# A change to a kernel

A Trainium2 kernel in raw Bass. Each change is traced through the code before it is run; then its result is given, and at the end why.

## The inputs

From the reference program:

~~~python
D_MODEL = 1024
BATCH = 1
SEQ = 256
DEPTH = 2
CHUNK = 64
Q_BLOCK = 128
RMS_EPS = 1e-6
LN_EPS = 1e-5
ROPE_THETA = 500000.0
ROPE_FRACTION = 4
DIFF_HEADS = D_MODEL // 256
DIFF_HEAD_DIM = 64
DIFF_WIDTH = DIFF_HEADS * 2 * DIFF_HEAD_DIM
CONV_CHANNELS = D_MODEL - DIFF_WIDTH
CONV_WIDTH = 31
SSM_CHANNELS = D_MODEL // 4
SSM_GROUP = 16
SSM_GROUPS = SSM_CHANNELS // SSM_GROUP
SSM_STATE = 64
DT_MIN = 1e-3
DT_MAX = 1e-1
MLA_V_DIM = 128
MLA_HEADS = (D_MODEL - SSM_CHANNELS) // MLA_V_DIM
MLA_NOPE_DIM = 128
MLA_ROPE_DIM = 64
MLA_Q_RANK = D_MODEL // 4
MLA_KV_RANK = D_MODEL // 8
MLA_ROPE_THETA = 10000.0
D_FF = -(-8 * D_MODEL // (3 * 256)) * 256
EVEN_IN = 3 * DIFF_WIDTH + 2 * CONV_CHANNELS
ODD_IN = SSM_CHANNELS + MLA_Q_RANK + MLA_KV_RANK + MLA_ROPE_DIM
GRID_W = 64
CTX_LEN = 256
HEAD_DIM = 64
NA_HEADS = 8
NA_WIN_H = 8
NA_WIN_W = 16
GQA_Q_HEADS = 8
GQA_KV_HEADS = 2
GQA_REP = GQA_Q_HEADS // GQA_KV_HEADS
NA_WIDTH = NA_HEADS * HEAD_DIM
EPS = 1e-6
def setup_inputs(seed=0):
    out = dict(first_inputs(seed))
    for name, value in second_inputs(seed + 1).items():
        if name != "x":
            out[name + "_2"] = value
    return out
def setup_inputs(seed=0):
    import zlib
    import numpy as np
    out = dict(_drawn_inputs(seed))
    spreads = {}
    factors = {'l0_mix_post': 2.814,
     'l0_subln': 3.302,
     'l0_conv_ln_g': 3.852,
     'l0_conv_ln_b': 3.678,
     'l0_ffn_pre': 3.1,
     'l0_ffn_post': 4.4,
     'l1_mix_pre': 4.204,
     'l1_mix_post': 5.059,
     'l1_a_re': 8.0,
     'l1_a_im': 2.829,
     'l1_log_dt': 3.027,
     'l1_b_re': 4.218,
     'l1_b_im': 3.778,
     'l1_c_re': 3.853,
     'l1_c_im': 4.103,
     'l1_b_glu': 8.0,
     'l1_q_norm': 8.0,
     'l1_kv_norm': 5.542,
     'l1_ffn_pre': 4.02,
     'l1_ffn_post': 6.093,
     'b_mod_2': 5.56,
     'norm1_2': 8.0,
     'na_rpb_2': 8.0,
     'q_gain_2': 8.0,
     'k_gain_2': 8.0,
     'norm2_2': 5.361,
     'final_norm_2': 2.82}
    for name, (base, spread) in spreads.items():
        noise = np.random.default_rng([zlib.crc32(name.encode()), seed]).standard_normal(out[name].shape)
        drawn = base * np.exp(spread * noise) if base else spread * noise
        out[name] = __import__('jax').numpy.asarray(drawn.astype(out[name].dtype))
    for name, factor in factors.items():
        out[name] = (out[name] * factor).astype(out[name].dtype)
    return out
~~~

## The kernel

This version passes the check below. Parts that the changes do not touch are left out, as marked.

~~~python
from contextlib import ExitStack
import numpy as np
import concourse.bass as bass
from concourse import mybir
F32 = mybir.dt.float32
F32R = mybir.dt.float32r
I32 = mybir.dt.int32
ALU = mybir.AluOpType
ACT = mybir.ActivationFunctionType
AX_X = mybir.AxisListType.X
P = 128
D = 1024
SEQ = 256
# ... lines 14 to 29 left out
CONV_C, CONV_W, CONV_T = D // 2, 31, (D // 2) // P
TAP_GROUPS, TAP_COLS = 8, SEQ + 28
SSM_C, SSM_T, SSM_J = D // 4, (D // 4) // P, 8
MH, MN, MR, MV = 6, 128, 64, 128
HD, NAH, GQH, GKV = 64, 8, 8, 2
RPB_R, RPB_C = 15, 31
CTX, XS = 0, 1
# ... lines 37 to 70 left out
        return np.arange(SEQ, dtype=f)[:, None] * inv[None, :]
# ... lines 72 to 127 left out
class Plan:
    def __init__(self):
        self.count, self.tiles, self.order, self.first, self.source = 0, {}, [], {}, {}
# ... lines 131 to 139 left out
        self.first[name] = self.count
# ... lines 141 to 160 left out
        self.first[name] = self.count
# ... lines 162 to 165 left out
        self.first[name] = self.count
        for _ in range(n):
# ... lines 168 to 177 left out
    def end(self, name):
        at = self.order.index(name) + 1
        return self.first[self.order[at]] if at < len(self.order) else self.count
def build(nc, a, out):
    plan = Plan()
# ... lines 183 to 215 left out
    FFNS = [n for n in plan.order if n.startswith("ffn")]
# ... lines 217 to 237 left out
    POOL_STATES = 3
# ... lines 239 to 248 left out
    with ExitStack() as stack:
        def sb(name, shape, dt=F32, st=stack):
            return st.enter_context(nc.sbuf_tensor(name, shape, dt))
        def sem(name):
            return stack.enter_context(nc.semaphore(name))
# ... lines 254 to 267 left out
        Y = sb("Y", [P, TT, D])
# ... lines 269 to 280 left out
        def view(phase, *shape, at=None):
            n = int(np.prod(shape))
            at = used.get(phase, 0) if at is None else at
            used[phase] = max(used.get(phase, 0), at + n)
            assert at + n <= ARENA, (phase, at + n)
            v = arena[:, at:at + n]
            names = "abcd"[:len(shape)]
            return v.rearrange(f"p ({' '.join(names)}) -> p {' '.join(names)}",
                               **dict(zip(names[:-1], shape[:-1]))) if len(shape) > 1 else v
        KEEP = 2 * SSM_J * SEQ + 2 * SSM_J * P
        pc, ps_ = view("ssm", SSM_J, SEQ), view("ssm", SSM_J, SEQ)
        bt = [view("ssm", SSM_J, P), view("ssm", SSM_J, P)]
        used["l0"] = KEEP
        qk = Y
        qkT = view("l0", 2 * DHEADS, SEQ)
        v0 = view("l0", TT, DW)
        s0, s1 = view("l0", 2 * DHEADS, P), view("l0", 2 * DHEADS, SEQ)
        u0, g0 = view("l0", TT, CONV_C), view("l0", TT, CONV_C)
        PAD = CONV_W - 1
        uT = view("l0", CONV_T, PAD + SEQ + 1)
        w0T = view("l0", DHEADS, P, at=KEEP)
        w1T = view("l0", 2 * DHEADS, P, at=KEEP + DHEADS * P)
# ... lines 303 to 311 stand in the diff
        ptmp = view("l0", SSM_J, SEQ, at=KEEP + 4096)
        angle, sin_half, sin_n, cos_n = (bt[0].rearrange("p a b -> p (a b)")[:, 256 * i:256 * i + 256]
                                         .rearrange("p (j n) -> p j n", j=SSM_J) for i in range(4))
# ... lines 315 to 317 left out
        sg1, h1 = view("ff1", TT, GU_W), view("ff1", TT, GU_W)
        late_raw = {"ffn1": view("ff1", KD, SEQ, at=KEEP + 3456)}
        sums = view("ff1", MOD_BLOCKS, 2, SEQ)
# ... lines 321 to 326 left out
        v1 = view("l1", TT, MH * MV)
        qnT, knT = view("l1", MH, SEQ), view("l1", MH, SEQ)
        qrT = view("l1", MH // 2, SEQ)
        krT = xf[:, 1, :].rearrange("p (two n) -> p two n", two=2)
        p1 = view("l1", 3, SEQ)
        uT1 = Y[:, :, MH * MN:]
        pT1 = view("l1", 2, 2, SEQ, at=proj_at)
        k1 = Y[:, :, 0:MH * MN]
        qr = xf[:, :, 0:384]
        key_strip = p1.rearrange("p a b -> p (a b)")[:, 2 * SEQ - 64:]
        spun = extra[:, TT * D - 512:]
# ... lines 338 to 343 stand in the diff
        qT, gqT = view("b2", 4, SEQ), view("b2", 4, SEQ)
        p2 = view("b2", 2, 512)
        pT_at = used["b2"]
        pT2 = view("b2", 2, 4, SEQ)
        bias_at = used["b2"]
        bias = view("b2", NAH, 6, 64)
        kT, vv = [None, None], [None, None]
        gkT, gv = [None, None], [None, None]
        for s in (CTX, XS):
            kT[s], vv[s] = view("b2", 4, SEQ), view("b2", TT, 512)
            gkT[s], gv[s] = view("b2", GKV, SEQ), view("b2", TT, P)
# ... lines 355 to 364 left out
        late_raw["ffn_c0"] = view("b2", KD, SEQ, at=2 * TT * D)
        late_sums["ffn_c0"] = [s.rearrange("p (s n) -> p s n", s=2) for s in
                               [p2[:, i, :] for i in range(2)] +
                               [view("b2", 512, at=pT_at + 2 * TT * GU_W + 512 * i) for i in range(2)] +
                               [Y[:, t, 512 * i:512 * i + 512] for t in range(TT) for i in range(2)] +
                               [gates[:, 1, D + 512 * i:D + 512 * i + 512] for i in range(2)]]
        bank = [stack.enter_context(nc.psum_tensor(f"bank{i}", [P, 512], F32)) for i in range(8)]
        scratch, modbank = bank[6], bank[7]
        qk_bank0 = [bank[4], bank[5], bank[0], bank[1]]
        b_bank = [bank[6], bank[0], bank[1], bank[6]]
# ... lines 375 to 380 stand in the diff
            s, e = VCOL[name]
            return vec[:, s:e] if k is None else vec[:, s + k:s + k + 1]
        def R_(name):
# ... lines 384 to 411 left out
        dt, mag, th, th16, kf, cs, sn, fre, fim, t8a, t8b, den = (scalars(8) for _ in range(12))
        ki = scalars(8).bitcast(I32)
        fgain = arena[:, 0:D]
        con_in, vec_in, row_in, b_in, c_in, glu_in = (sem(n) for n in ("con_in", "vec_in", "row_in", "b_in", "c_in", "glu_in"))
        x_in, ctx_in, gain_in, fgain_in, bias_in = (sem(n) for n in ("x_in", "ctx_in", "gain_in", "fgain_in", "bias_in"))
        root_spread, norm_mid = sem("root_spread"), sem("norm_mid")
        out_stored, x_in1, ident_in, lo_first = sem("out_stored"), sem("x_in1"), sem("ident_in"), sem("lo_first")
        x_half, out_rows, acc_done = sem("x_half"), sem("out_rows"), sem("acc_done")
        tap_set, tap_used, tap_out = sem("tap_set"), sem("tap_used"), sem("tap_out")
        raw_loaded = [sem(f"raw_loaded{i}") for i in range(RING)]
        hi_ready, lo_ready, chunk_used = sem("hi_ready"), sem("lo_ready"), sem("chunk_used")
        const_set = sem("const_set")
        norm_ss, norm_std, norm_xn = sem("norm_ss"), sem("norm_std"), sem("norm_xn")
        norm_tr, norm_col, norm_xt, xt_split = sem("norm_tr"), sem("norm_col"), sem("norm_xt"), sem("xt_split")
        evac, o_rows, res_half = sem("evac"), sem("o_rows"), sem("res_half")
        y_half, res_ss, res_std, res_done = (sem(n) for n in ("y_half", "res_ss", "res_std", "res_done"))
        silu_ready, h_ready, hid_tr, hid_split = sem("silu_ready"), sem("h_ready"), sem("hid_tr"), sem("hid_split")
        dve_step, act_step = sem("dve_step"), sem("act_step")
        c_silu, c_set, disc_a, disc_v, b_bar, b_tr, b_ev = (sem(n) for n in ("c_silu", "c_set", "disc_a", "disc_v", "b_bar", "b_tr", "b_ev"))
        lam_p, lam_e = sem("lam_p"), sem("lam_e")
        mod_row, mod_tr, mod_ready = sem("mod_row"), sem("mod_tr"), sem("mod_ready")
        mod_loaded, mod_acc, mod_added = [sem("mod_loaded0"), sem("mod_loaded1")], sem("mod_acc"), sem("mod_added")
        glu_sig, glu_done, rope_done = sem("glu_sig"), sem("glu_done"), sem("rope_done")
        qk_tr, qk_ev, sc_done, max_done, exp_done, w_done = (sem(n) for n in ("qk_tr", "qk_ev", "sc_done", "max_done", "exp_done", "w_done"))
# ... lines 436 to 445 stand in the diff
            sem(n) for n in ("at_sc", "at_max", "at_exp", "at_p", "at_rinv", "at_tr", "at_ev", "at_pv", "at_y"))
        scale_set, bias_set, g_sq, g_std, qkv_ready, qt_tr, qt_ev = (
            sem(n) for n in ("scale_set", "bias_set", "g_sq", "g_std", "qkv_ready", "qt_tr", "qt_ev"))
        gate_sig, m_ready, m_tr, m_ev, gate_mm, gate_set, fin_ss, fin_std, fin, fin_half, fin_root, fin_gain, fin_act, end_done = (
            sem(n) for n in ("gate_sig", "m_ready", "m_tr", "m_ev", "gate_mm", "gate_set", "fin_ss", "fin_std", "fin", "fin_half", "fin_root", "fin_gain", "fin_act", "end_done"))
# ... lines 451 to 476 left out
        def _(sp):
            def load_x(half, loaded):
                for t in range(TT):
                    sp.dma_start(X[:, t, half], a["x"][t * P:t * P + P, half]).then_inc(loaded, 16)
            load_x(slice(0, D // 2), x_in)
            sp.dma_start(con[:, 0:P], a["consts"][:, 0:P]).then_inc(ident_in, 16)
            sp.dma_start(vec[:, :], a["vecs"]).then_inc(vec_in, 16)
            def slot_free(j):
                if j >= RING and j - RING in plan.whole:
                    sp.wait_ge(chunk_used, j - RING + 1)
                elif j >= RING:
                    sp.wait_ge(lo_ready, plan.split(j - RING + 1))
                    if j - RING < FIRST_LOWS:
                        sp.wait_ge(lo_first, j - RING + 1)
            def load(j):
# ... lines 492 to 501 left out
                for d, s in parts:
                    sp.dma_start(d, s).then_inc(raw_loaded[j % RING], 16)
# ... lines 504 to 513 left out
            def load_ffn(name, between=None):
                j0 = plan.first[name]
# ... lines 516 to 521 left out
                if j0 - 1 in plan.whole:
                    sp.wait_ge(chunk_used, j0)
                def load_mod(part, col):
                    k = slice(part * KD // 2, (part + 1) * KD // 2)
                    src = w_mod[LATE_MOD[name]][part * D // 2:(part + 1) * D // 2, bass.ds(col, SEQ)]
                    sp.dma_start(late_raw[name][:, k, :], src.rearrange("(k p) n -> p k n", p=P)).then_inc(mod_loaded[part], 16)
                def load_step(i, done, mod_load=lambda part: None):
                    for c in range(GU_CH + DN_CH):
                        j = j0 + GU_CH + c
                        sp.wait_ge(lo_ready, i * RING + done * RING + plan.split(j - RING + 1))
# ... lines 532 to 537 left out
                def next_mod(i):
                    def mod_load(part):
                        sp.wait_ge(mod_acc, i * 2 * KD + late_no[name] * MOD_BLOCKS * 2 * KD + KD * (part + 1))
# ... lines 541 to 557 left out
            def load_ctx():
                sp.wait_ge(chunk_used, plan.mod_end[1])
                sp.wait_ge(z_glu, 1)
                sp.wait_ge(xt_split, split_at["out1"] + 1)
                sp.dma_start(C[:, :, :], a["ctx"].rearrange("(t p) d -> p t d", p=P)).then_inc(ctx_in, 16)
            for name in plan.order:
                if name == "in1":
                    sp.wait_ge(res_done, TT)
                    for i, w in enumerate(("c_re", "c_im")):
                        sp.dma_start(cz[i], a[w].rearrange("p (j c) -> p j c", j=SSM_J)).then_inc(c_in, 16)
# ... lines 568 to 573 stand in the diff
                            load_x(slice(D // 2, D), x_in1)
                        if j == 3:
                            sp.dma_start(con[:, P:], a["consts"][:, P:]).then_inc(con_in, 16)
                            sp.dma_start(row[:, :], a["rows"].broadcast_to([P, NR])).then_inc(row_in, 16)
                            sp.dma_start(gain[:, :], a["post"][0:1, :].broadcast_to([P, D])).then_inc(gain_in, 16)
            sp.wait_ge(xt_split, n_split)
            sp.dma_start(fgain, a["post"][4:5, :].broadcast_to([P, D])).then_inc(fgain_in, 16)
            def store(t, n):
                half = slice(512 * n, 512 * n + 512)
                sp.dma_start(out[t * P:(t + 1) * P, half], Y[:, t, half]).then_inc(out_stored, 16)
            sp.wait_ge(fin_act, 1)
            store(0, 1)
            sp.wait_ge(fin, 1)
            store(0, 0)
            sp.wait_ge(fin_act, 2)
            store(1, 0)
            sp.wait_ge(fin, 2)
            store(1, 1)
            sp.wait_ge(out_stored, 16 * 2 * TT)
# ... lines 593 to 595 left out
        def _(pool):
            def lo(j, n):
# ... lines 598 to 600 left out
                if j < FIRST_LOWS:
                    nc.gpsimd.tensor_tensor(wl[:, s, 0:h], raw[:, s, 0:h], words(wh)[:, s, 0:h], ALU.subtract)\
                      .then_inc(lo_ready, 1)
                    return
# ... lines 605 to 617 stand in the diff
                nc.gpsimd.tensor_tensor(z_cos.rearrange("p (a b) -> p a b", a=2), scanned.rearrange("p (a b) -> p a b", a=2),
                                        cosj.unsqueeze(1).broadcast_to([P, 2, SEQ]), ALU.mult).then_inc(x_turned, 1)
                pool.wait_ge(x_turned, a + 3)
                nc.gpsimd.tensor_tensor(z_cos[:, 0:SEQ], z_cos[:, 0:SEQ], z_sin[:, 0:SEQ], ALU.subtract).then_inc(x_state, 1)
                nc.gpsimd.tensor_tensor(z_cos[:, SEQ:], z_cos[:, SEQ:], z_sin[:, SEQ:], ALU.add).then_inc(x_state, 1)
            for name in plan.order:
# ... lines 624 to 629 stand in the diff
                        lo(j0 + c, HALF)
                    with pool.Fori(0, FF_STEPS - 1) as i:
                        for c in range(RING):
                            s = (j0 + c) % RING
                            pool.wait_ge(hi_ready, i * RING + plan.split(j0 + RING + c + 1))
                            nc.gpsimd.tensor_tensor(wl[:, s, :], raw[:, s, :], words(wh)[:, s, :], ALU.subtract)\
                              .then_inc(lo_ready, 1)
                else:
                    for j in range(j0, plan.end(name)):
# ... lines 639 to 641 left out
            for t, n, halves in ((0, 1, 2), (1, 0, 3)):
                half = slice(512 * n, 512 * n + 512)
                pool.wait_ge(fin_half, halves)
                nc.gpsimd.tensor_tensor(Y[:, t, half], X[:, t, half], fgain[:, half], ALU.mult).then_inc(fin_gain, 1)
        @block.scalar
        def _(act):
# ... lines 648 to 662 left out
            def step(ins):
                steps[0] += 1
                ins.then_inc(act_step, 1)
            def settle():
                act.wait_ge(act_step, steps[0])
# ... lines 668 to 702 left out
            def norm_turned(name, scale, shift):
                n, banks = norm_no[name], turn_banks(name)
                for pair in range(KD // 2):
                    act.wait_ge(norm_tr, 4 * early_no[name] + pair + 1)
                    for k in (2 * pair, 2 * pair + 1):
                        src = banks[pair][:, 256 * (k % 2):256 * (k % 2) + 256]
                        nc.scalar.activation(src, src, ACT.Identity, scale=scale(k), bias=shift(k)).then_inc(norm_xt, 1)
# ... lines 710 to 751 left out
            def post_ffn(name):
# ... lines 753 to 764 left out
                act.wait_ge(chunk_used, plan.end(name))
# ... lines 766 to 769 left out
            def ffn(name, sg, pieces=(), ahead=lambda: None):
                f, j0 = FFNS.index(name), plan.first[name]
# ... lines 772 to 779 left out
                act.wait_ge(chunk_used, j0 + GU_CH)
# ... lines 781 to 804 left out
                act.wait_ge(chunk_used, j0 + FF_CH - 2 * DN_CH)
# ... lines 806 to 823 left out
            nc.scalar.activation(csilu, V_("c"), ACT.Silu).then_inc(c_silu, 1)
# ... lines 825 to 830 left out
            for t, b in enumerate(pair_of("in0", 1)):
                nc.scalar.activation(g0[:, t, :], b[:, :], ACT.Sigmoid, scale=back[:, t:t + 1]).then_inc(glu_sig, 1)
            def evac_u(b):
# ... lines 834 to 851 stand in the diff
            def evac_qk0(b):
                act.wait_ge(qk_tr, b + 1)
                nc.scalar.activation(qkT[:, 2 * b:2 * b + 2, :], qk_bank0[b][:, :].rearrange("p (a b) -> p a b", a=2),
# ... lines 855 to 859 left out
            act.wait_ge(chunk_used, last_of("in0", 4))
            for t, b in enumerate(pair_of("in0", 4)):
                ins = nc.scalar.activation(v0[:, t, :], b[:, :], ACT.Copy, scale=back[:, t:t + 1])
# ... lines 863 to 874 stand in the diff
                n = (P, SEQ)[qb]
                for i in range(2 * DHEADS):
                    b = (bank[4 + i // per], bank[i // per])[qb]
# ... lines 878 to 884 stand in the diff
            for b in range(2):
                nc.scalar.activation(w1T[:, 4 * b:4 * b + 4, :], bank[b][:, :].rearrange("p (a b) -> p a b", a=4),
                                     ACT.Copy).then_inc(wt_ev, 1)
            act.wait_ge(disc_v, 1)
            nc.scalar.activation(mag, t8a, ACT.Exp).then_inc(disc_a, 1)
            nc.scalar.activation(sin_n, angle, ACT.Sin).then_inc(disc_a, 1)
            nc.scalar.activation(sin_half, angle, ACT.Sin, scale=0.5).then_inc(disc_a, 1)
            for qb in range(2):
# ... lines 893 to 899 stand in the diff
              .then_inc(conv_sq, 1)
            act.wait_ge(conv_var, 1)
            nc.scalar.activation(scratch[:, 0:SEQ], scratch[:, SEQ:], ACT.Sqrt, bias=eps5).then_inc(conv_std, 1)
# ... lines 903 to 908 left out
            for c in range(CONV_T):
                nc.scalar.activation(bank[2 + c // 2][:, SEQ * (c % 2):SEQ * (c % 2) + SEQ], yc[:, c, :], ACT.Silu,
                                     scale=V_("ln_g", c), bias=V_("ln_b", c)).then_inc(conv_z, 1)
# ... lines 912 to 933 left out
            def latent_root(i):
                act.wait_ge(lat_ss, i + 1)
                nc.scalar.activation(lsd[:, 2 * i:2 * i + 2], lsq[:, 2 * i:2 * i + 2], ACT.Sqrt, scale=1.0 / (256, 128)[i],
                                     bias=eps6).then_inc(lat_std, 1)
            def evac_latent(i):
                act.wait_ge(lat_tr, i + 1)
                for k in ((0, 1), (2,))[i]:
                    nc.scalar.activation(xf[:, k // 2, 256 * (k % 2):256 * (k % 2) + 256],
                                         lat_bank[i][:, 256 * (k % 2):256 * (k % 2) + 256], ACT.Identity,
                                         scale=V_("q_norm", k) if k < 2 else V_("kv_norm", 0), bias=zero).then_inc(lat_ev, 1)
# ... lines 944 to 962 left out
            def evac_mla(b):
                act.wait_ge(mla_tr, b + 1)
                src = bank[b % 4]
                two = src[:, :].rearrange("p (a b) -> p a b", a=2)
# ... lines 967 to 1013 left out
            last = [tile[2][-1][0] for tile in plan.tiles["out1"]]
# ... lines 1015 to 1019 left out
            for c in range(SSM_T):
                nc.scalar.activation(yv[:, 256 * c:256 * c + 256], scratch[:, 256 * c:256 * c + 256], ACT.Sigmoid,
                                     bias=V_("b_glu", c)).then_inc(z_sig, 1)
# ... lines 1023 to 1047 left out
            def half_block(s, l, ahead=lambda: None):
# ... lines 1049 to 1083 left out
                def exps(u):
# ... lines 1085 to 1090 left out
                    nc.scalar.activation(p_slots[u % 4][:, 0:keys], unit_bank(u)[:, 0:keys], ACT.Exp,
                                         bias=nmax[:, g % 4:g % 4 + 1], accum_out=rsum2[:, u % 8:u % 8 + 1])\
# ... lines 1093 to 1157 left out
        def _(dve):
            v = nc.vector
            steps = [0]
            def step(ins):
                steps[0] += 1
                ins.then_inc(dve_step, 1)
            def settle(back=0):
                dve.wait_ge(dve_step, steps[0] - back)
# ... lines 1166 to 1225 left out
            def post(name, banks, after_halves=lambda: None):
# ... lines 1227 to 1237 left out
                def addition(n, t, done):
                    x = X[:, t, 512 * n:512 * n + 512]
                    v.scalar_tensor_tensor(out=x, in0=branch(n, t), scalar=rstd[:, t:t + 1], in1=x, op0=ALU.mult,
                                           op1=ALU.add).then_inc(done, 1)
# ... lines 1242 to 1262 left out
            def ffn(name, sg, h, meanwhile=None, ahead=None):
                f = FFNS.index(name)
                def hidden(banks, i=None):
# ... lines 1266 to 1277 left out
                    v.tensor_tensor(hl[:, :, :], src, words(hh)[:, :, :], ALU.subtract).then_inc(hid_split, 1)
# ... lines 1279 to 1291 left out
            def spread(t, *shape):
                return t.broadcast_to([P, *shape])
# ... lines 1294 to 1296 left out
            step(v.memset(ones[:, :], 1.0))
            step(v.memset(hot[:, :], 0.0))
            step(v.memset(avg[:, :], 1.0 / CONV_C))
# ... lines 1300 to 1305 stand in the diff
            v.engine_nop().then_inc(const_set, 1)
            def low_half(j):
                n = size(j) // 2
                dve.wait_ge(hi_ready, j + 1)
                v.tensor_tensor(wl[:, j, n:2 * n], raw[:, j, n:2 * n], words(wh)[:, j, n:2 * n], ALU.subtract).then_inc(lo_first, 1)
# ... lines 1311 to 1316 left out
            for i, (q, k) in enumerate((("lq1", "lk1"), ("lq2", "lk2"))):
                v.tensor_tensor_reduce(R_(q), R_(q), R_(k), 1.0, 0.0, ALU.mult, ALU.add, lamp[:, i:i + 1]).then_inc(lam_p, 1)
# ... lines 1319 to 1324 left out
            for c in range(CONV_T):
                n = slice(4 * TAP_GROUPS * c, 4 * TAP_GROUPS * c + 4 * TAP_GROUPS)
                v.tensor_tensor(tap_w[:, n], spread(tap_mask[:, :].unsqueeze(1), 4 * TAP_GROUPS, 32),
                                spread(w[:, n], 4 * TAP_GROUPS, 32), ALU.mult).then_inc(tap_set, 1)
# ... lines 1329 to 1379 left out
            def state_tables():
# ... lines 1381 to 1389 left out
                v.tensor_tensor(bbar[0], bbar[0], btmp[0], ALU.subtract).then_inc(b_bar, 1)
                v.tensor_tensor(bbar[1], bbar[1], btmp[1], ALU.add).then_inc(b_bar, 1)
# ... lines 1392 to 1523 left out
            v.tensor_tensor(yc, yc, mean, ALU.subtract).then_inc(conv_xc, 1)
# ... lines 1525 to 1528 left out
            v.tensor_tensor(yc, yc, spread(scratch[:, SEQ:].unsqueeze(1), CONV_T, SEQ), ALU.mult).then_inc(conv_xc, 1)
# ... lines 1530 to 1532 left out
            def modulation(l):
                dve.wait_ge(chunk_used, plan.mod_end[l])
                v.tensor_copy(mod_rows, modbank[:, 0:SEQ]).then_inc(mod_row, 1)
# ... lines 1536 to 1562 left out
            def rest_of_mod(name):
                l, no = LATE_MOD[name], late_no[name]
                dve.wait_ge(mod_added, no + 1)
                v.tensor_copy(mod_rows, modbank[:, 0:SEQ]).then_inc(mod_row, 1)
# ... lines 1567 to 1602 left out
            latent_squares(1)
            latent_rows(1)
            def state_space():
                def two(x):
# ... lines 1607 to 1617 stand in the diff
                    settle()
                    dve.wait_ge(bu_taken, j + 1)
                    step(v.tensor_tensor(spun[:, 0:SEQ], spun[:, 0:SEQ], scanned[:, 0:SEQ], ALU.add))
# ... lines 1621 to 1636 stand in the diff
                    step(v.scalar_tensor_tensor(out=z_sin[:, 0:SEQ], in0=zi, scalar=-1.0, in1=sinj, op0=ALU.mult, op1=ALU.mult))
                    step(v.tensor_tensor(z_sin[:, SEQ:], zr, sinj, ALU.mult))
                    step(v.tensor_tensor(two(z_cos), two(scanned), cos2, ALU.mult))
                    settle()
                    v.tensor_tensor(z_cos, z_cos, z_sin, ALU.add).then_inc(x_state, 1)
                    dve.wait_ge(x_state, j + 1)
                    yield
# ... lines 1644 to 1703 left out
            def norm_scale(s, l, which):
                g = V_(f"norm{1 if which == 1 else 2}_{l}")
                v.scalar_tensor_tensor(out=as24(nscale), in0=mod_cols(l, which, s), scalar=1.0, in1=as24(g),
                                       op0=ALU.add, op1=ALU.mult).then_inc(scale_set, 1)
# ... lines 1708 to 1931 left out
            add = half_block(CTX, 0, lambda: post("ffn1", accb), lambda: early_norm(XS, 0))
            add = half_block(XS, 0, add, lambda: early_norm(CTX, 1))
# ... lines 1934 to 1968 left out
        def _(pe):
            mm, tr = nc.tensor.matmul, nc.tensor.transpose
# ... lines 1971 to 1981 left out
            def tile_chunk(name, i, part, shift=0, rows_done=None):
# ... lines 1983 to 1988 left out
                for r, t in by_row if rows_done else by_weight:
                    k = k0 + r
                    first, last = part == 0 and r == 0, part == len(parts) - 1 and r == rows - 1
# ... lines 1992 to 2080 left out
            def ffn(name, h, between=lambda: None, ahead=None):
                f, j0 = FFNS.index(name), plan.first[name]
# ... lines 2083 to 2225 left out
            for i in range(5):
                if i >= 3:
                    pe.wait_ge(evac, plan.tile_no["in0"] + i - 2)
                for part, (j, k0, rows) in enumerate(plan.tiles["in0"][i][2]):
# ... lines 2230 to 2242 left out
                    if (i, part) == (3, 1):
                        pe.wait_ge(u_ev, 1)
# ... lines 2245 to 2254 left out
            for qb in range(2):
                n, per = ((P, 4), (SEQ, 2))[qb]
                for h in range(DHEADS):
                    for half in range(2):
                        i, c = h + DHEADS * half, slice(64 * half, 64 * half + 64)
                        b = bank[(4 if qb == 0 else 0) + i // per][:, (i % per) * n:(i % per) * n + n]
# ... lines 2261 to 2294 stand in the diff
                    for kc in range(qb + 1):
                        w = w0T[:, h, :] if qb == 0 else w1T[:, 2 * h + kc, :]
# ... lines 2297 to 2303 stand in the diff
            modulate("mod0_outputs")
            def normalised(at, src, done):
                for c in range(CONV_T):
                    ins = mm(scratch[:, at:at + SEQ], avg[:, :], src[:, SEQ * c:SEQ * c + SEQ], start=c == 0, stop=c == CONV_T - 1,
                             skip_group_check=True)
                ins.then_inc(done, 1)
            pe.wait_ge(tap_out, CONV_T)
            normalised(0, yc.rearrange("p a b -> p (a b)"), conv_mean)
# ... lines 2312 to 2322 left out
            def ahead_of_norm(mods, norm):
                modulate(mods, slice(0, 2))
                rows_turn(norm, (0, 1))
                modulate(mods, slice(2, None))
            ahead_of_norm("mod0_norm", "ffn0")
            ffn("ffn0", h1, lambda: mod_turn(0))
            pe.wait_ge(mod_ready, 4)
            ahead_of_norm("mod1_in", "mix1")
            def b_turn(b):
# ... lines 2332 to 2338 stand in the diff
                ins.then_inc(bu_done, 1)
            def state(j):
                pe.wait_ge(x_state, j + 1 + max(0, j + 1 - POOL_STATES))
                y = state_bank[:, SEQ * (j // 4):SEQ * (j // 4) + SEQ]
                for i in range(2):
                    ins = mm(y, cz[i][:, j, :], z_cos[:, SEQ * i:SEQ * i + SEQ], start=j == 0 and i == 0, stop=j % 4 == 3 and i == 1,
# ... lines 2345 to 2647 left out
~~~

## The check

Each version is built for the chip and then run in the instruction-level simulator with its race detector on. The run must end, and the outputs must be finite and agree with the reference within bounds. A version can fail by a data race, a semaphore race, a deadlock, NaN or inf, wrong values, a read of memory that it has not written, or a refusal by the build. The simulator fills memory that was never written with NaN and refuses most reads of bytes that still belong to an earlier tile.

## Change 1, to the kernel above

~~~diff
--- before.py
+++ after.py
@@ -303,9 +303,10 @@
         o0 = u0
         yc = view("l0", CONV_T, SEQ, at=KEEP + 2048 + 1024 + 1024 + 2048 + 1024)
         tap_w = arena[:, 0:CONV_T * 4 * TAP_GROUPS * 32].rearrange("p (n c) -> p n c", c=32)
-        shifted = [view("l0", 2, TAP_COLS) for _ in range(5)]
-        shifted += [Y.rearrange("p t d -> p (t d)")[:, 2 * TAP_COLS * i:2 * TAP_COLS * i + 2 * TAP_COLS]
-                    .rearrange("p (a b) -> p a b", a=2) for i in range(3)]
+        shifted0, shifted1b = view("l0", 4, 2, TAP_COLS), view("l0", 1, 2, TAP_COLS)
+        shifted1a = Y.rearrange("p t d -> p (t d)")[:, 0:3 * 2 * TAP_COLS].rearrange("p (q a b) -> p q a b", q=3, a=2)
+        shifted = [shifted0[:, q] for q in range(4)] + [shifted1a[:, q] for q in range(3)] + [shifted1b[:, 0]]
+        u_copy = nc.dram_tensor("u_copy", (2, 32, 4, 2, PAD + SEQ + 1), F32, kind="Internal").ap()
         bbar = [view("l0", SSM_J, P, at=KEEP + 7296 + i * 1024) for i in range(2)]
         braw = [view("l0", SSM_J, P, at=KEEP + 4096 + i * 1024) for i in range(2)]
         btmp = [view("l0", SSM_J, P, at=KEEP + 3072), view("l0", SSM_J, P, at=KEEP + 6144)]
@@ -338,6 +339,7 @@
         scanned = extra[:, TT * D - 1024:TT * D - 512]
         z_cos = extra[:, TT * D - 1536:TT * D - 1024]
         z_sin = view("l1", 512, at=ARENA - 512)
+        turned = Y[:, 1, 0:512]
         yv, zv = z_cos, scanned
         wglu = Y[:, 0, 0:512].rearrange("p (k n) -> p k n", k=2)
         gates = view("b2", TT, 2 * D)
@@ -375,6 +377,9 @@
         lat_bank, ut_bank, drive_bank, state_bank, mla_out = (bank[2], bank[5]), bank[0], [bank[6], bank[4]], bank[5], bank[3]
         accb = [[bank[0], bank[1]], [bank[2], bank[3]]]
         gub, gub0 = bank[4:6], bank[0:2]
+        conv_out = [scratch[:, 0:SEQ], scratch[:, SEQ:], modbank[:, SEQ:], scratch[:, 0:SEQ]]
+        def shift_of(b, j, strips):
+            return u_copy[b, :, strips, :, j:j + TAP_COLS].rearrange("ch q c x -> ch (q c) x")
         def C_(name):
             return con[:, CCOL[name][0]:CCOL[name][1]]
         def V_(name, k=None):
@@ -436,10 +441,10 @@
         wt_tr, wt_ev, pv_done, o_sq, o_std, o_norm, o_tr = (sem(n) for n in ("wt_tr", "wt_ev", "pv_done", "o_sq", "o_std", "o_norm", "o_tr"))
         u_tr, u_ev, conv_mean, conv_sq, conv_var, conv_std, conv_xc, conv_z = (
             sem(n) for n in ("u_tr", "u_ev", "conv_mean", "conv_sq", "conv_var", "conv_std", "conv_xc", "conv_z"))
-        shift_in = [sem("shift_in0"), sem("shift_in1")]
+        shift_in, u_out = [sem("shift_in0"), sem("shift_in1")], [sem("u_out0"), sem("u_out1")]
         lat_ss, lat_std, lat_xn, lat_tr, lat_ev = (sem(n) for n in ("lat_ss", "lat_std", "lat_xn", "lat_tr", "lat_ev"))
         ssm_ut, ssm_uev, mla_rope, mla_tr, mla_ev = (sem(n) for n in ("ssm_ut", "ssm_uev", "mla_rope", "mla_tr", "mla_ev"))
-        x_scan, x_turned = sem("x_scan"), sem("x_turned")
+        x_spun, x_scan, x_turned = sem("x_spun"), sem("x_scan"), sem("x_turned")
         c_neg, uq_ev, bu_done, bu_taken, x_state, y_state, y_skip, z_gelu, z_glu, z_sig = (
             sem(n) for n in ("c_neg", "uq_ev", "bu_done", "bu_taken", "x_state", "y_state", "y_skip", "z_gelu", "z_glu", "z_sig"))
         at_sc, at_max, at_exp, at_p, at_rinv, at_tr, at_ev, at_pv, at_y = (
@@ -568,6 +573,13 @@
                 if name.startswith("ffn"):
                     load_ffn(name, load_ctx if name == "ffn1" else None)
                 else:
+                    if name == "mod0_scores":
+                        sp.wait_ge(u_out[1], 16)
+                        for j in range(4):
+                            sp.dma_start(shifted1b[32 * j:32 * j + 32].rearrange("p q c x -> p (q c) x"), shift_of(1, j, slice(3, 4))).then_inc(shift_in[1], 16)
+                        sp.wait_ge(qk_tr, 4)
+                        for j in range(4):
+                            sp.dma_start(shifted1a[32 * j:32 * j + 32].rearrange("p q c x -> p (q c) x"), shift_of(1, j, slice(0, 3))).then_inc(shift_in[1], 16)
                     for j in range(plan.first[name], plan.end(name)):
                         load(j)
                         if j == 1:
@@ -605,13 +617,18 @@
                 nc.gpsimd.tensor_tensor(wl[:, s, 0:h], raw[:, s, 0:h], words(wh)[:, s, 0:h], ALU.subtract)
                 nc.gpsimd.tensor_tensor(wl[:, s, h:n], raw[:, s, h:n], words(wh)[:, s, h:n], ALU.subtract)\
                   .then_inc(lo_ready, 1)
+            def spin(j):
+                n = j - POOL_STATES
+                pool.wait_ge(bu_taken, POOL_STATES + 2 * n + 2)
+                nc.gpsimd.tensor_tensor(spun[:, 0:SEQ], spun[:, 0:SEQ], turned[:, SEQ:], ALU.add).then_inc(x_spun, 1)
+                nc.gpsimd.tensor_tensor(spun[:, SEQ:], spun[:, SEQ:], turned[:, 0:SEQ], ALU.subtract).then_inc(x_spun, 1)
             def state(j):
                 cosj, sinj = pc[:, j, :], ps_[:, j, :]
                 zr, zi = scanned[:, 0:SEQ], scanned[:, SEQ:]
                 a = 3 * (j - POOL_STATES)
                 if j > POOL_STATES:
                     pool.wait_ge(x_state, j + j - POOL_STATES)
-                pool.wait_ge(x_scan, j - POOL_STATES + 1)
+                pool.wait_ge(x_scan, 2 * (j - POOL_STATES) + 2)
                 nc.gpsimd.tensor_tensor(z_sin[:, 0:SEQ], zi, sinj, ALU.mult).then_inc(x_turned, 1)
                 nc.gpsimd.tensor_tensor(z_sin[:, SEQ:], zr, sinj, ALU.mult).then_inc(x_turned, 1)
                 pool.wait_ge(y_state, j)
@@ -624,6 +641,7 @@
                 j0 = plan.first[name]
                 if name == "out1":
                     for j in range(POOL_STATES, SSM_J):
+                        spin(j)
                         state(j)
                 if name.startswith("ffn"):
                     for c in range(RING):
@@ -834,18 +852,19 @@
                 act.wait_ge(u_tr, b + 1)
                 nc.scalar.activation(uT[:, 2 * b:2 * b + 2, PAD:PAD + SEQ], scratch[:, :].rearrange("p (a b) -> p a b", a=2),
                                      ACT.Copy).then_inc(u_ev, 1)
-            def shift_copies(b, strips):
-                for q in strips:
-                    for j in range(4):
-                        act.dma_start(shifted[4 * b + q][32 * j:32 * j + 32], uT[32 * q:32 * q + 32, 2 * b:2 * b + 2, j:j + TAP_COLS])\
-                           .then_inc(shift_in[b], 16)
+            def copy_u(b):
+                act.wait_ge(u_ev, b + 1)
+                act.dma_start(u_copy[b].rearrange("ch q c x -> q ch (c x)"), uT[:, 2 * b:2 * b + 2].rearrange("p c x -> p (c x)"))\
+                   .then_inc(u_out[b], 16)
             in0_until(2, 3)
             evac_u(0)
+            copy_u(0)
             in0_until(3, 1)
             evac_u(1)
-            act.wait_ge(u_ev, 2)
-            shift_copies(0, range(4))
-            shift_copies(1, range(1))
+            copy_u(1)
+            act.wait_ge(u_out[0], 16)
+            for j in range(4):
+                act.dma_start(shifted0[32 * j:32 * j + 32].rearrange("p q c x -> p (q c) x"), shift_of(0, j, slice(0, 4))).then_inc(shift_in[0], 16)
             nc.scalar.activation(dt, V_("log_dt"), ACT.Exp).then_inc(disc_a, 1)
             act.wait_ge(lam_p, 2)
             nc.scalar.activation(lamp, lamp, ACT.Exp).then_inc(lam_e, 1)
@@ -863,12 +882,10 @@
                 step(ins) if t == 0 else ins.then_inc(evac, 1)
             evac_qk0(2)
             evac_qk0(3)
-            shift_copies(1, range(1, 4))
-            def evac_conv(b):
-                act.wait_ge(tap_used, b + 1)
-                for c in range(2 * b, 2 * b + 2):
-                    nc.scalar.activation(yc[:, c, :], scratch[:, SEQ * (c % 2):SEQ * (c % 2) + SEQ], ACT.Identity, bias=V_("dw_b", c))\
-                      .then_inc(tap_out, 1)
+            def evac_conv(*channels):
+                for c in channels:
+                    act.wait_ge(tap_used, c + 1)
+                    nc.scalar.activation(yc[:, c, :], conv_out[c], ACT.Identity, bias=V_("dw_b", c)).then_inc(tap_out, 1)
             for qb in range(2):
                 act.wait_ge(max_done, qb + 1)
                 s, per = ((s0, 4), (s1, 2))[qb]
@@ -878,7 +895,7 @@
                     c = (i % per) * n
                     nc.scalar.activation(s[:, 2 * (i % DHEADS) + i // DHEADS, :], b[:, c:c + n], ACT.Exp, bias=mx0[:, 8 * qb + i:8 * qb + i + 1],
                                          accum_out=sm0[:, 8 * qb + i:8 * qb + i + 1]).then_inc(exp_done, 1)
-            evac_conv(0)
+            evac_conv(0, 1)
             act.wait_ge(wt_tr, 1)
             nc.scalar.activation(w0T, bank[4][:, :].rearrange("p (a b) -> p a b", a=DHEADS), ACT.Copy).then_inc(wt_ev, 1)
             act.wait_ge(wt_tr, 2)
@@ -893,7 +910,7 @@
                 act.wait_ge(o_sq, qb + 1)
                 nc.scalar.activation(osd[:, 4 * qb:4 * qb + 4], osq[:, 4 * qb:4 * qb + 4], ACT.Sqrt, scale=1.0 / (2 * DH),
                                      bias=eps6).then_inc(o_std, 1)
-            evac_conv(1)
+            evac_conv(2, 3)
             hi_until(plan.first["out0"] + 4)
             act.wait_ge(conv_xc, 1)
             nc.scalar.activation(s1.rearrange("p a b -> p (a b)")[:, 0:CONV_T * SEQ], yc.rearrange("p a b -> p (a b)"), ACT.Square)\
@@ -1300,6 +1317,7 @@
             step(v.memset(cw[:, :, :], 0.0))
             step(v.memset(uT[:, :, 0:PAD], 0.0))
             step(v.memset(uT[:, :, PAD + SEQ:], 0.0))
+            step(v.memset(modbank[:, SEQ:], 0.0))
             settle()
             step(v.memset(hot[:, 23:24], 1.0))
             settle()
@@ -1607,11 +1625,25 @@
                     return x.rearrange("p (a b) -> p a b", a=2)
                 for j in range(SSM_J):
                     dve.wait_ge(bu_done, j + 1)
-                    if j > POOL_STATES:
-                        dve.wait_ge(x_turned, 3 * (j - POOL_STATES))
                     b = drive_bank[j % 2]
                     cosj, sinj = pc[:, j, :], ps_[:, j, :]
-                    cos2 = spread(cosj.unsqueeze(1), 2, SEQ)
+                    cos2, sin2 = (spread(x.unsqueeze(1), 2, SEQ) for x in (cosj, sinj))
+                    decay = mag[:, j:j + 1].broadcast_to([P, SEQ])
+                    if j >= POOL_STATES:
+                        n = j - POOL_STATES
+                        if n:
+                            dve.wait_ge(x_scan, 2 * n)
+                        v.tensor_tensor(two(spun), two(b[:, :]), cos2, ALU.mult).then_inc(bu_taken, 1)
+                        v.tensor_tensor(two(turned), two(b[:, :]), sin2, ALU.mult).then_inc(bu_taken, 1)
+                        yield
+                        if n:
+                            dve.wait_ge(x_turned, 3 * n)
+                        for i in range(2):
+                            dve.wait_ge(x_spun, 2 * n + i + 1)
+                            v.tensor_tensor_scan(scanned[:, SEQ * i:SEQ * i + SEQ], decay, spun[:, SEQ * i:SEQ * i + SEQ], 0.0,
+                                                 ALU.mult, ALU.add).then_inc(x_scan, 1)
+                        yield
+                        continue
                     step(v.tensor_tensor(two(spun), two(b[:, :]), cos2, ALU.mult))
                     step(v.tensor_tensor(scanned[:, 0:SEQ], b[:, SEQ:], sinj, ALU.mult))
                     v.tensor_tensor(scanned[:, SEQ:], b[:, 0:SEQ], sinj, ALU.mult).then_inc(bu_taken, 1)
@@ -1621,16 +1653,11 @@
                     step(v.tensor_tensor(spun[:, SEQ:], spun[:, SEQ:], scanned[:, SEQ:], ALU.subtract))
                     settle()
                     yield
-                    decay = mag[:, j:j + 1].broadcast_to([P, SEQ])
                     for i in range(2):
-                        ins = v.tensor_tensor_scan(scanned[:, SEQ * i:SEQ * i + SEQ], decay, spun[:, SEQ * i:SEQ * i + SEQ], 0.0,
-                                                   ALU.mult, ALU.add)
-                        step(ins) if i == 0 or j < POOL_STATES else ins.then_inc(x_scan, 1)
-                    if j < POOL_STATES:
-                        settle()
+                        step(v.tensor_tensor_scan(scanned[:, SEQ * i:SEQ * i + SEQ], decay, spun[:, SEQ * i:SEQ * i + SEQ], 0.0,
+                                                  ALU.mult, ALU.add))
+                    settle()
                     yield
-                    if j >= POOL_STATES:
-                        continue
                     zr, zi = scanned[:, 0:SEQ], scanned[:, SEQ:]
                     if j:
                         dve.wait_ge(y_state, j)
@@ -2261,34 +2288,35 @@
                         ins = mm(b, qkT[c, h, qb * P:qb * P + P], qkT[c, DHEADS + h, 0:n], start=True, stop=True,
                                  skip_group_check=True)
                 ins.then_inc(sc_done, 1)
-            def conv(b, first, last, mods):
-                j0, pieces, n = plan.first[mods], plan.end(mods) - plan.first[mods], last - first
-                for i in range(first, last):
-                    for j in range((i - first) * pieces // n, (i + 1 - first) * pieces // n):
+            def conv(c, first, last, mods=None):
+                j0, pieces = (plan.first[mods], plan.end(mods) - plan.first[mods]) if mods else (0, 0)
+                b, e = divmod(c, 2)
+                for g in range(first, last):
+                    for j in range((g - first) * pieces // (last - first), (g + 1 - first) * pieces // (last - first)):
                         mod_chunk(j0 + j)
-                    e, g = divmod(i, TAP_GROUPS)
                     for q in range(4):
-                        ins = mm(scratch[32 * q:32 * q + 32, SEQ * e:SEQ * e + SEQ], tap_w[:, (4 * (2 * b + e) + q) * TAP_GROUPS + g, :],
-                                 shifted[4 * b + q][:, e, 4 * g:4 * g + SEQ], start=g == 0, stop=g == TAP_GROUPS - 1,
+                        ins = mm(conv_out[c][32 * q:32 * q + 32], tap_w[:, (4 * c + q) * TAP_GROUPS + g, :],
+                                 shifted[4 * b + q][:, e, 4 * g:4 * g + SEQ], start=g == 0 and c != 2, stop=g == TAP_GROUPS - 1,
                                  skip_group_check=True)
-                if last == 2 * TAP_GROUPS:
+                if last == TAP_GROUPS:
                     ins.then_inc(tap_used, 1)
             pe.wait_ge(tap_set, CONV_T)
-            pe.wait_ge(u_ev, 2)
-            pe.wait_ge(shift_in[0], 16 * 16)
-            conv(0, 0, 2 * TAP_GROUPS, "mod0_scores")
+            pe.wait_ge(shift_in[0], 4 * 16)
+            conv(0, 0, TAP_GROUPS, "mod0_scores")
+            conv(1, 0, TAP_GROUPS)
+            pe.wait_ge(shift_in[1], 8 * 16)
+            conv(2, 0, TAP_GROUPS)
             pe.wait_ge(w_done, 1)
             for h in range(DHEADS):
                 ins = tr(bank[4][:, h * P:h * P + P], s0[:, 2 * h, :], ident)
             ins.then_inc(wt_tr, 1)
-            pe.wait_ge(shift_in[1], 16 * 16)
             pe.wait_ge(tap_out, 2)
-            conv(1, 0, 6, "mod0_rows")
+            conv(3, 0, 3, "mod0_rows")
             pe.wait_ge(w_done, 2)
             for i in range(2 * DHEADS):
                 ins = tr(bank[i // 4][:, (i % 4) * P:(i % 4) * P + P], s1[:, 2 * (i // 2), (i % 2) * P:(i % 2) * P + P], ident)
             ins.then_inc(wt_tr, 1)
-            conv(1, 6, 10, "mod0_turned")
+            conv(3, 3, 5, "mod0_turned")
             for qb in range(2):
                 pe.wait_ge(wt_ev, (1, 3)[qb])
                 for h in range(DHEADS):
@@ -2297,7 +2325,7 @@
                         ins = mm(bank[2 + qb][:, h * P:h * P + P], w, v0[:, kc, h * P:h * P + P], start=kc == 0,
                                  stop=kc == qb, skip_group_check=True)
                 ins.then_inc(pv_done, 1)
-            conv(1, 10, 2 * TAP_GROUPS, "mod0_values")
+            conv(3, 5, TAP_GROUPS, "mod0_values")
             pe.wait_ge(o_norm, 2)
             for b in range(2):
                 turn(bank[4 + b], lambda i, t: o0[:, t, (2 * b + i) * P:(2 * b + i + 1) * P], o_tr)
@@ -2332,7 +2360,7 @@
                 turn(b_bank[b], lambda i, t: bbar[i][:, 2 * b + t, :], b_tr)
             def drive(j):
                 if j >= 2:
-                    pe.wait_ge(bu_taken, j - 1)
+                    pe.wait_ge(bu_taken, j - 1 + max(0, j - 1 - POOL_STATES))
                 for i in range(2):
                     ins = mm(drive_bank[j % 2][:, SEQ * i:SEQ * i + SEQ], bt[i][:, j, :], uT1[:, j // 4, :], start=True, stop=True,
                              skip_group_check=True)
~~~

### Trace

1. Hunks in order.
- `shifted` regrouped into `shifted0` (4 strips), `shifted1a` (3 strips in `Y`), `shifted1b`; new DRAM `u_copy` (2,32,4,2,287).
- `turned = Y[:, 1, 0:512]`.
- `conv_out`: halves of bank 6, upper half of bank 7 (`modbank`); helper `shift_of`.
- New semaphores `u_out[0..1]`, `x_spun`.
- SP: eight shift DMAs at `mod0_scores`.
- Pool: `spin(j)`, `x_scan` wait doubled.
- ACT: `copy_u`, four shift DMAs, `evac_conv` per channel.
- DVE: memset of `modbank[:, SEQ:]`; new branch for j >= 3.
- PE: `conv` per channel, no `start` for c = 2; `drive` wait recounted.

2. `copy_u` access patterns. The source `uT[:, 2b:2b+2]` as "p (c x)" is 128 x 574 contiguous elements, since PAD+SEQ+1 = 287. The destination "q ch (c x)" is [4, 32, 574], with q step 574 and ch step 2296. Partition 32q+ch maps to (q, ch), so the element counts (73472) and the order agree. The two sides differ in rank, and the builder's handling of that is not printed. The slowest dims are 4 and 128, which by the DMA page of the Trainium skill gives k = 4 engines; only the full 16 means landed, and both waits use 16.

3. `shift_of`. In `u_copy[b, :, strips, :, j:j+284]`, the q step 574 equals 2 x 287, so (q c) merges. The destination strips have q step 568 = 2 x 284, which merges too. For j = 3 the columns are 3..287, inside the row. The value at shifted[4b+q][32j+ch, c, x] is uT[32q+ch, 2b+c, j+x], the same as the removed copies. The list maps q = 0..2 of b = 1 to `shifted1a` and q = 3 to `shifted1b`, matching `slice(0, 3)` and `slice(3, 4)`. Arena use stays 5 x 568.

4. Who writes `uT` before `copy_u`? The middle comes from `evac_u(b)`, closed by `act.wait_ge(u_ev, b + 1)`. The pads come from DVE memsets before `const_set`. PE's transposes use `ident`, loaded by DMA, so the link from `const_set` to ACT is in omitted lines. `copy_u(0)` sits one evacuation earlier than the old copies, after `u_tr` >= 1. `u0` passes through DVE work that follows the `settle()` in DVE's stream, if line 1329 onward forms it there; those lines are left out.

5. SP order: can the new waits close a cycle? SP waits `u_out[1]` >= 16 and `qk_tr` >= 4 before loading the `mod0_scores` pieces. `copy_u(1)` needs `in0_until(3, 1)` and `u_tr` 2, which depend on `in0` chunks. `qk_tr` 4 belongs to PE's `in0` phase before the scores. PE first touches `mod0_scores` in `conv(0, ...)`, after both. The position of `mod0_scores` in `plan.order` and any ACT `hi` work on those pieces before `copy_u(1)` are left out. If `in0` is loaded before that name, no cycle forms. The overwrite of `Y` (`qk`) is held back by `qk_tr` >= 4, the last transpose that reads it. Counts: `shift_in[0]` 4 x 16 = 64 and `shift_in[1]` 8 x 16 = 128, both full totals.

6. Bank 6. `pe.wait_ge(u_ev, 2)` was removed; does `conv(0)` overwrite `scratch` under `evac_u(1)`? The four shift DMAs are issued after `copy_u(1)`'s `wait_ge(u_ev, 2)`, and PE waits `shift_in[0]` 64, so the order holds by transitivity.
 `evac_conv(0, 1)` reads `scratch[:, 0:256]` after `tap_used` >= 1 only, while `conv(1)` writes `scratch[:, 256:]` in the same bank. The PSUM page says a different address in one bank and quadrant still collides. Is the read held past `conv(1)`? ACT first issues 16 exps; the second eight wait `max_done` 2, which follows `sc_done` 2. All of that is triggered by the scores, issued on PE before `conv(0)`. Nothing printed makes ACT wait on `conv(1)`. ACT reaches `wait_ge(tap_used, 1)` and is released when `conv(0)` ends, the moment PE begins the 32 matmuls of `conv(1)`, which cover all four quadrants and have no wait before them. `conv(0)` is paced by weight loads that SP starts only after `qk_tr` 4, so ACT is likely parked there already. The old code raised `tap_used` only after both halves. The read of channel 0 and the writes of channel 1 are unordered on bank 6, though their bytes are disjoint.
 `conv(3)` on `scratch[:, 0:256]` waits `tap_out` 2, which closes that reuse.

7. Bank 7. `conv(2)` accumulates without `start` onto the memset zeros. Overwrite and add give the same result at g = 0, and later groups add because the bits are set. No `mod_chunk` runs inside `conv(2)`, so no `start` clears the bits midway. Whether the mod matmuls use `start` or touch columns 256.. is omitted. `evac_conv(2, 3)` reads `modbank[:, 256:]` after `tap_used` 3 and `o_sq` 2. At that time PE runs `conv(3, 5, 8, "mod0_values")`, whose `mod_chunk` calls feed the bank that `modulation` reads as `modbank[:, 0:SEQ]`. `o_sq` follows `pv_done`, which precedes that call, so the ACT read is unordered against those writes: a second same-bank overlap, again on disjoint columns.

8. State counts. `bu_taken`: 1, 2, 3 after j = 0..2, then 5, 7, 9, 11, 13. `spin` waits 5 + 2n: 5 at j = 3, 13 at j = 7. `drive(j)` needs j-2 finished: j = 2 waits 1, j = 4 waits 3, j = 5 waits 4+1 = 5, j = 7 waits 6+3 = 9. All match. The two increments per j come from one engine in order.

9. State hazards. DVE rewrites `spun` and `turned` after `x_scan` >= 2n; those scans waited `x_spun` 2n, so Pool's reads are complete. Scans rewrite `scanned` after `x_turned` >= 3n. For n = 0 the j = 2 reads end at `dve.wait_ge(x_state, 3)`. Pool order is spin(3), state(3), spin(4): `bu_taken` 7 needs `x_scan` 2 and `bu_done` 5, the latter from `drive(4)`, which waits `bu_taken` 3, so there is no cycle in the printed lines. `spin` reads SBUF only, which is legal on GpSimd. The arithmetic is re = cos·br + sin·bi and im = cos·bi − sin·br, as before.

10. `turned` overlaps `k1 = Y[:, :, 0:768]` at t = 1, but not `wglu` (t = 0) or `uT1` (columns 768 up). Pool runs these states at `out1`; whether `k1` is dead when DVE reaches j = 3 is in omitted lines.

11. Weighing. Counts, layouts and values close. Left open are the DMA rank mismatch, by unprinted builder handling, and, by omitted lines, among others the SP order and `k1`. The printed faults are same-bank overlaps on disjoint bytes: bank 6 in step 6, met first and likely concurrent, then bank 7 in step 7. A byte-level detector would let both through; the check names bank conflicts as races, and the per-channel `tap_used` wait removes an order that the old code held. The forecast is a PSUM bank conflict between `evac_conv(0)` and `conv(1)`.

Verdict before the run: it fails with a data race (chance of passing: 40 in 100).

### Result

The version failed with a data race.

~~~text
PsumBankConflict: PSUM bank conflict (core 0): Activation READ(bank6) and the earlier PE WRITE(bank6) both use PSUM bank 6, partitions 0-31, and nothing orders them: the earlier instruction is PE instruction #427 and engine Activation is only synchronized with PE instructions through #410.
Prior Instruction I-8113 :  PE Matmult out=[dt.float32@bank6_set+256:[[512, 32], [1, 256]]] in=[dt.float32@arena_set+15784:[[18560, 128], [1, 256]], dt.float32@arena_set+1152:[[18560, 128], [1, 32]]] start_tensor_calc=False stop_tensor_calc=False tile_size=(128, 32) tile_position=(0, 0) 
Current Instruction I-2601 : ACT Activation wait:S[tap_used]>=1 out=[dt.float32@arena_set+13312:[[18560, 128], [1, 256]]] in=[dt.float32@bank6_set:[[512, 128], [1, 256]], dt.float32@vec_set+195:[[347, 128], [1, 1]], 1, 0] func=ActivationFunctionType.Identity  update:S[tap_out]++1
~~~

## Trying a fix

Step 6 found this: Activation I-2601, evac_conv(0), waits only for tap_used >= 1, knows PE through #410, and meets #427 of conv(1) at bank6+256. Step 7's overlap on bank 7 is the same slip. Reads must follow each pair's second channel, and mod0_outputs must await them.

~~~diff
--- before.py
+++ after.py
@@ -885,5 +885,5 @@
             def evac_conv(*channels):
                 for c in channels:
-                    act.wait_ge(tap_used, c + 1)
+                    act.wait_ge(tap_used, 2 * (c // 2) + 2)
                     nc.scalar.activation(yc[:, c, :], conv_out[c], ACT.Identity, bias=V_("dw_b", c)).then_inc(tap_out, 1)
             for qb in range(2):
@@ -2330,4 +2330,5 @@
             for b in range(2):
                 turn(bank[4 + b], lambda i, t: o0[:, t, (2 * b + i) * P:(2 * b + i + 1) * P], o_tr)
+            pe.wait_ge(tap_out, CONV_T)
             modulate("mod0_outputs")
             def normalised(at, src, done):
@@ -2336,5 +2337,4 @@
                              skip_group_check=True)
                 ins.then_inc(done, 1)
-            pe.wait_ge(tap_out, CONV_T)
             normalised(0, yc.rearrange("p a b -> p (a b)"), conv_mean)
             x_ready("out0", 2)
~~~

Channels 0 and 1 wait for 2, channels 2 and 3 for 4. After 2, conv(3) awaits tap_out 2; after 4, mod0_outputs awaits tap_out 4. No cycle forms: o_norm 2 already needs the roots that ACT issues just before evac_conv(2, 3). The hidden risks are the life of k1 under turned, the preservation of the zeros in bank 7, and left-out uses of that bank. They keep the odds moderate. Chance of passing: 68 in 100.

The patched version passed the check.

The run confirms that ordering reads against matmuls by bank clears the check; it was not run on a chip. The patch cures the fault. Channel 0's overlap with `conv(1)` is given up, channel 2 waits for `conv(3)`, and `mod0_outputs` for all reads. "Reads must follow each pair's second channel" is too strong: `conv(1)` could instead wait for channel 0's read. Nor does it give channel 2's reason: no other channel is in bank 7, and what its read must be kept apart from are the `mod_chunk` writes that step 7 places there. The bank 7 part, untested alone, and the `o_norm` claim guess at left-out lines.

## Why change 1 failed

The rule is on the Trainium skill's PSUM page: two engines on one bank and quadrant need an order, even on disjoint columns. Before change 1, `if last == 2 * TAP_GROUPS` raised `tap_used` only after both halves of the bank were written.

A chip could give a wrong result (not run): if the read and the matmuls overlap in time, that raises `PSUM_COLLISION`, and colliding reads mostly return wrong data.

The trace in hindsight. Step 6 decided it and holds: it named the engine pair and the order lost with per-channel `tap_used`. Step 11's clause "the check names bank conflicts as races" is not borne out by the printed check, which lists a data race and says nothing of banks; only the message shows that a bank conflict counts.

The message settles step 11's doubt about a byte-level detector: the check reports by bank and partitions, although the columns are disjoint. Steps 2, 4, 5 and 10 rested on left-out lines or builder behaviour (DMA rank mismatch, the pad memsets, SP order, `k1` under `turned`). The patched version keeps those lines, which clears them in the simulator only. It also keeps the memset of bank 7 and `conv(2)` without `start`, and passes with them.

Step 6's "likely parked there already" was a guess that the finding did not need. Step 7 rested on unprinted `mod_chunk` lines, and its overlap stays unconfirmed: no run shown reports it, and the patched version orders it together with the first.

To carry over. When a completion semaphore is split finer, from once per PSUM bank to once per half, check for each released ScalarE or VectorE access whether TensorE still writes other columns of that bank and quadrant. Either the wait covers the last such matmul, or the matmuls that it does not cover wait for the access to finish.
